# A change to a kernel

A Trainium2 kernel in raw Bass. Each change is traced through the code before it is run; then its result is given, and at the end why.

## The inputs

From the reference program:

~~~python
D_MODEL = 1024
BATCH = 1
SEQ = 1024
DEPTH = 2
DEC_BATCH = 8
DEC_SEQ = 1
PAST_LEN = 4096
PAGE_SIZE = 128
MIX_W = D_MODEL
MLA_V = 128
MLA_W = D_MODEL // 2
MLA_HEADS = MLA_W // MLA_V
MLA_NOPE = 128
MLA_ROPE = 64
MLA_QK = MLA_NOPE + MLA_ROPE
Q_LORA = (3 * D_MODEL) // 8
KV_LORA = D_MODEL // 4
ROPE_THETA = 10000.0
ATTN_SCALE = MLA_QK ** -0.5
Q_BLOCK = 128
RWKV_W = D_MODEL // 4
RWKV_HEAD = 64
RWKV_HEADS = RWKV_W // RWKV_HEAD
DECAY_LORA = 64
ICLR_LORA = 64
SHIFT_W = 3 * RWKV_W + DECAY_LORA + ICLR_LORA
GN_EPS = 64e-5
GM_W = D_MODEL // 4
GM_GROUPS = 4
GM_GROUP_W = GM_W // GM_GROUPS
CHUNK = 128
IN_SPLITS = (Q_LORA, KV_LORA, MLA_ROPE, MLA_W, SHIFT_W, RWKV_W, GM_W, GM_W, GM_W)
IN_W = Q_LORA + KV_LORA + MLA_ROPE + MLA_W + SHIFT_W + RWKV_W + 3 * GM_W
RMS_EPS = 1e-6
kernel_name = "hybrid_mla_rwkv7_gmlp_step"
F32 = jnp.float32
~~~

The reference program's inputs, by name, type and shape:

~~~text
x_prompt: float32 [1, 1024, 1024]
x_sample: float32 [8, 1, 1024]
c_prompt: float32 [1, 1024]
c_sample: float32 [8, 1024]
cache_ckv: float32 [2, 320, 128, 256]
cache_kpe: float32 [2, 320, 128, 64]
page_table: int32 [8, 32]
state_wkv: float32 [2, 8, 4, 64, 64]
state_shift: float32 [2, 8, 896]
w_ada: float32 [2, 1024, 3072]
b_ada: float32 [2, 3072]
norm_pre_g: float32 [2, 1024]
norm_post_g: float32 [2, 1024]
w_in: float32 [2, 1024, 3136]
q_norm_g: float32 [2, 384]
kv_norm_g: float32 [2, 256]
w_uq: float32 [2, 384, 4, 192]
w_uk: float32 [2, 256, 4, 128]
w_uv: float32 [2, 256, 4, 128]
rw_mu: float32 [2, 896]
rw_w0: float32 [2, 256]
rw_w_decay_up: float32 [2, 64, 256]
rw_a0: float32 [2, 256]
rw_w_a_up: float32 [2, 64, 256]
rw_k_k: float32 [2, 256]
rw_k_a: float32 [2, 256]
rw_r_k: float32 [2, 4, 64]
rw_lnx_g: float32 [2, 256]
rw_lnx_b: float32 [2, 256]
gm_ln_g: float32 [2, 256]
gm_ln_b: float32 [2, 256]
gm_w_s: float32 [2, 4, 128, 128]
gm_b_s: float32 [2, 4, 128]
w_out: float32 [2, 1024, 1024]
~~~

## The kernel

This version passes the check below. Parts that the changes do not touch are left out, as marked.

~~~python
import itertools
from contextlib import ExitStack
import numpy as np
import concourse.bass as bass
from concourse import mybir
F32 = mybir.dt.float32
I32 = mybir.dt.int32
ALU = mybir.AluOpType
ACT = mybir.ActivationFunctionType
AX = mybir.AxisListType
P = 128
D = 1024
KT = D // P
S = 1024
NS = 8
T = S + NS
NT = S // P
DEPTH = 2
# ... lines 19 to 21 left out
PAGES, PAGE = 32, 128
# ... lines 23 to 26 left out
CH = T // 3
# ... lines 28 to 39 left out
BLOCKS = ([(f"q{i}", i * 128, 128) for i in range(3)]
# ... lines 41 to 44 left out
          + [(f"gg{i}", 2880 + i * 128, 128) for i in range(2)]
# ... lines 46 to 48 left out
def constants():
# ... lines 50 to 74 left out
    for t in range(9):
        pos = (t * P + i if t < NT else np.full(P, PAGES * PAGE)).astype(np.float32)
        ang = pos[:, None] * inv[None, :]
# ... lines 78 to 81 left out
def bass_hybrid_trunk(nc, a):
    with ExitStack() as ctx:
# ... lines 84 to 94 left out
        PB = ctx.enter_context(nc.psum_tensor("PB", [P, 8, 512], F32))
        R0 = sb("R0", [P, 8 * T])
        R1 = sb("R1", [P, 4096])
        RB = sb("RB", [P, 25792])
        R2, R3 = RB[:, 0:10 * T], RB[:, 10 * T:10 * T + 15416]
        R4 = sb("R4", [P, 7 * (T + 1)])
        WUQ = sb("WUQ", [P, 2304])
        CST = sb("CST", [P, NCONST])
        cT = sb("cT", [P, KT, 9])
        vec = sb("vec", [P, NV_])
        modT = sb("modT", [P, 24, 9])
        sc1 = sb("sc1", [P, KT, 9])
# ... lines 107 to 120 left out
        sm2 = sb("sm2", [P, 176])
# ... lines 122 to 125 left out
        mixT = R0[:].rearrange("p (k t) -> p k t", t=T)
        hT = R2[:, 0:8 * T].rearrange("p (k t) -> p k t", t=T)
        xt = RB[:, 8 * T:8 * T + 9 * D].rearrange("p (t d) -> p t d", d=D)
# ... lines 129 to 161 left out
        ORD = [0, 1, 2, 3, 4, 5, 8, 6, 7]
        rows = lambda t: P if t < NT else NS
        LAST = ORD[8]
        EDGE = ["s_vec", "s_mw0", "s_mw1", "s_mw2", "s_mw3", "s_x", "s_xh", "shift_full", "mw_used", "am_done", "mt_full", "mod_ready",
                "ss_done", "ms_ready", "rx_ready", "xn_ready", "tr_full", "tr_act", "tr_dve", "cp_ready", "s_y0", "s_y1", "s_y2",
                "om_full", "om_done", "mn_full", "mn_done", "cs_done", "vr_full", "ve_done", "sd_done", "gn_done", "o_full", "os_done",
                "om_ready", "or_ready", "ot_done", "y_done", "s_wo0", "s_wo1", "s_wo2", "s_wo3", "s_wo4", "s_gate", "s_or", "s_uv", "clear_done"]
# ... lines 169 to 192 left out
        def shift_weights(sp, m, k, to):
            sp.dma_start(to, a["w_ada"][m:m + 1, :, k, 0:2048].rearrange("o p c -> (o p) c")).then_inc(s_mw[k // 2], 16)
        def first_weights(sp, m):
            sp.dma_start(wkv_in, a["w_kv"][m:m + 1].rearrange("o p (k c) -> (o p) k c", k=KT)).then_inc(s_wkv, 16)
            for i in range(2):
                sp.dma_start(ring[:, i], a["w_in"][m:m + 1, :, i].rearrange("o p k c -> (o p) k c")).then_inc(win_in[i], 16)
            for k in range(KT):
# ... lines 200 to 202 left out
        def shifts(pe, k, w):
            for n in range(4):
                mm = pe.matmul(PB[32 * n:32 * n + 32, 5, :], cP[:, k, :], w[:, n * 512:(n + 1) * 512],
                               start=(k == 0), stop=(k == KT - 1), skip_group_check=True)
            return mm
        def turn_rows(pe, hf, k):
            for j in range(4):
                tr = pe.transpose(PB[:, TB[k % 4], j * P:(j + 1) * P], xt[:, hf * 4 + j, k * P:(k + 1) * P], ident)
            tr.then_inc(tr_full, 1)
        def turn_sample(pe):
            for k in range(KT):
                pe.transpose(PB[:, 4, k * NS:(k + 1) * NS], xt[0:NS, NT, k * P:(k + 1) * P], ident[0:NS, 0:NS])
# ... lines 215 to 235 left out
        def scaled_rows(dve, t):
            n = rows(t)
            dve.tensor_scalar(xt[0:n, t, :], xt[0:n, t, :], rx[0:n, t:t + 1], None, ALU.mult).then_inc(xn_ready, 1)
        first_ada = ada + [R0[:, 4128:6176], R0[:, 6176:8224]]
        with nc.Block() as block:
            @block.sync
            def _(sp):
                sp.dma_start(cT[:], a["cT"]).then_inc(s_c, 16)
                sp.dma_start(xt[:, 0:4, :], a["x_prompt"][0:512].rearrange("(t p) d -> p t d", p=P)).then_inc(s_x, 16)
                sp.dma_start(CST[:], a["consts"]).then_inc(s_xh, 16)
                sp.dma_start(xt[:, 4:8, :], a["x_prompt"][512:1024].rearrange("(t p) d -> p t d", p=P)).then_inc(s_xh, 16)
                sp.dma_start(xt[0:NS, NT, :], a["x_sample"]).then_inc(s_xh, 16)
                for k in range(KT):
# ... lines 249 to 254 left out
            def _(pe):
# ... lines 256 to 263 left out
                for k in range(KT):
# ... lines 265 to 271 left out
                for k in range(KT):
# ... lines 273 to 285 left out
            def _(dve):
# ... lines 287 to 293 left out
                dve.tensor_scalar(ms, ss, 1.0 / D, 1e-6, ALU.mult, ALU.add).then_inc(ms_ready, 1)
# ... lines 295 to 310 left out
            def _(act):
# ... lines 312 to 315 left out
                for t in ORD:
# ... lines 317 to 319 left out
                    sq = act.activation((RB[0:n, t * D:(t + 1) * D] if t < NT else RB[0:n, 17472:17472 + D]), xt[0:n, t, :], ACT.Square, accum_out=ss[0:n, t:t + 1])
                sq.then_inc(ss_done, 1)
                for k in range(KT):
# ... lines 323 to 333 left out
        for layer in range(DEPTH):
            lay = slice(layer, layer + 1)
# ... lines 336 to 398 left out
            def load(sp, q, freed=0):
                regs = [sp.alloc_register(f"page{layer}_{q}_{j}") for j in range(8)]
# ... lines 401 to 422 left out
            last32 = slice(T - 32, T)
# ... lines 424 to 432 left out
            rows = lambda t: P if t < NT else NS
            cols = lambda t: slice(t * P, t * P + rows(t))
            chunk = lambda c: slice(c * CH, (c + 1) * CH)
            pairbank = lambda x, s: PB[:, 3 * s + x, 0:QT]
            def part(b, hf, s):
                n, lo = BLOCKS[b][0], hf * HT + s * QT
# ... lines 439 to 441 left out
                if n[0] == "g":
                    return mixT[:, f, lo:lo + QT]
# ... lines 444 to 446 left out
            JOBS = [("gv", 8), ("gvs", 0)] + [("gv", t) for t in range(8)] \
# ... lines 448 to 452 left out
            NI = NT * H
# ... lines 454 to 459 left out
            X = RB[:, 15464:15464 + 4 * T].rearrange("p (i t) -> p i t", t=T)
# ... lines 461 to 463 left out
            Lr, rL, mxr, nbr = (sm2[:, o:o + 32] for o in (0, 32, 64, 96))
            cmid, cend, e0 = (sm2[:, o:o + 2 * NCH].rearrange("p (f i) -> p f i", f=2) for o in (64, 96, 128))
            decs = sm2[:, 160:176].rearrange("p (f i) -> p f i", f=2)
# ... lines 467 to 479 left out
            halves = [(j, hf) for j in range(len(JOBS)) for hf in range(2) if JOBS[j][0] != "gvs"]
            halves[-3], halves[-2] = halves[-2], halves[-3]
            def feed(n):
                for _ in range(n):
                    j, hf = halves.pop(0)
                    plan.append(("F", j, hf))
                    if hf:
                        plan.append(("E", j, 0))
                    if hf and JOBS[j + 1:] and JOBS[j + 1][0] == "gvs":
# ... lines 489 to 495 left out
            left = len(halves) - 36
# ... lines 497 to 534 left out
            for t in range(NT):
# ... lines 536 to 542 left out
            assert not halves
            with nc.Block() as block:
                @block.sync
                def _(sp):
# ... lines 547 to 557 left out
                    for i in range(4, len(BLOCKS)):
# ... lines 559 to 566 left out
                        if i == 2 * NPAIR - 1:
                            sp.wait_ge(ckv_fin, 9)
                            sp.dma_start(a["ckv"][lay, 0:S].rearrange("o (t p) c -> p (o t) c", p=P), kvraw[:, 0:NT, 0:KVL]).then_inc(s_out, 16)
                            sp.dma_start(a["ckv"][lay, S:T].rearrange("o p c -> (o p) c"), kvraw[0:NS, NT, 0:KVL]).then_inc(s_out, 16)
                            sp.wait_ge(kpe_fin, 1)
                            sp.dma_start(a["kpe"][lay, 0:S].rearrange("o (t p) c -> p (o t) c", p=P), kpeo[:, 0:NT, 0:RP]).then_inc(s_out, 16)
                            sp.dma_start(a["kpe"][lay, S:T].rearrange("o p c -> (o p) c"), kpeo[0:NS, NT, 0:RP]).then_inc(s_out, 16)
# ... lines 574 to 596 left out
                def _(pe):
# ... lines 598 to 608 left out
                    def pair(m):
                        i, j = 2 * m, 2 * m + 1
                        W0, W1 = ring[:, i % 4], ring[:, j % 4]
                        pe.wait_ge(win_in[i % 4], 16 * (i // 4 + 1))
                        for s in range(2):
                            if m:
                                pe.wait_ge(st_act, 4 * m - 1 + s)
                            product(W0[:, 0:4], B11, 0, s, True).then_inc(st_full, 1)
                        pe.wait_ge(sum_done, 2 * m + 2)
                        for s in range(2):
                            if m:
                                pe.wait_ge(st_dve, 10 * m - 3 + s)
                            product(S2, T2, 1, s, True).then_inc(st_full, 1)
                        for s in range(2):
                            pe.wait_ge(st_act, 4 * m + 1 + s)
                            product(W0[:, 4:8], B21, 0, s, False).then_inc(st_full, 1)
                        for s in range(2):
                            pe.wait_ge(st_dve, 10 * m + 1 + s)
                            product(W1[:, 0:4], T3, 1, s, False).then_inc(st_full, 1)
                        if m == 0:
                            pe.wait_ge(gate_done, 1)
                        for s in range(2):
                            if m:
                                pe.wait_ge(st_dve, 10 * m - 1 + s)
                            product(S1, T1, 2, s, True).then_inc(st_full, 1)
                        pe.wait_ge(win_in[j % 4], 16 * (j // 4 + 1))
                        for s in range(2):
                            pe.wait_ge(st_dve, 10 * m + 3 + s)
                            product(W1[:, 4:8], T4, 1, s, False).then_inc(st_full, 1)
                        pe.wait_ge(sum_done, 2 * m + 3)
                        for s in range(2):
                            pe.wait_ge(st_dve, 10 * m + 5 + s)
                            product(S4, B22, 2, s, False).then_inc(st_full, 1)
                    pe.wait_ge(s_wkv, 16)
                    for t in range(9):
                        free_small("kv", t)
                        for k in range(KT):
                            if t < NT:
                                mm = pe.matmul(smlbank("kv", t)[:, 0:KVW], hT[:, k, cols(t)], wkv_in[:, k, :],
                                               start=(k == 0), stop=(k == KT - 1))
# ... lines 649 to 664 left out
                    pe.wait_ge(s_gw, 16 * KT)
                    for k in range(KT):
                        for c in range(4):
                            mm = pe.matmul(PB[32 * c:32 * c + 32, 5, 0:256], cP[:, k, :], gwt[k][:, c * 256:(c + 1) * 256],
                                           start=(k == 0), stop=(k == KT - 1), skip_group_check=True)
# ... lines 670 to 695 left out
                    def q_rotary(t):
                        free_small("qp", t)
                        for k in range(3):
                            mm = pe.matmul(smlbank("qp", t)[0:rows(t), 0:256], qd[:, k, cols(t)], wuq[:, k, 512:768],
# ... lines 700 to 708 left out
                    for m in range(NPAIR):
                        pair(m)
# ... lines 711 to 776 left out
                    for t in range(8):
# ... lines 778 to 780 left out
                        for k in range(2):
                            mm = pe.matmul(smlbank("v", t), ckvT[:, k, cols(t)], wuv[:, k, :], start=(k == 0), stop=(k == 1))
                        mm.then_inc(sm_full, 1)
                    def project(j, hf):
                        n, c = JOBS[j]
                        if hf == 0:
# ... lines 787 to 793 left out
                        for k in range(4 * hf, 4 * hf + 4):
                            if n == "gv":
                                w2 = ring[:, 0:2, k, :]
                                if c < NT:
                                    mm = pe.matmul(jobbank(j)[:, 0:256].rearrange("p (w c) -> p w c", w=2), hT[:, k, cols(c)], w2,
                                                   start=(k == 0), stop=(k == KT - 1))
# ... lines 800 to 807 left out
                            else:
                                mm = pe.matmul(jobbank(j)[:, 0:CH], ring[:, blkno[n] % 4, k, :], hT[:, k, chunk(c)],
                                               start=(k == 0), stop=(k == KT - 1))
                        if hf == 1:
# ... lines 812 to 885 left out
                    def sample_rows():
                        pe.wait_ge(z_done0, NT - 1)
# ... lines 888 to 918 left out
                def _(act):
                    def full(n):
                        act.wait_ge(big_full, bigno[n] + 1)
                    def latent_square(t):
                        act.wait_ge(kv_done, t + 1)
                        return act.activation(R0[:, 6 * T + (t % 8) * KVL:6 * T + (t % 8 + 1) * KVL], kvraw[:, t, 0:KVL], ACT.Square, accum_out=sskv[:, t:t + 1])
# ... lines 925 to 932 left out
                    def after(m):
# ... lines 934 to 937 left out
                        for b in (2 * m, 2 * m + 1):
                            n = BLOCKS[b][0]
                            f = int(n[-1])
                            if n[0] == "q":
                                act.activation(qsq[:, f, :], qd[:, f, :], ACT.Square)
                                act.activation(qd[:, f, :], qd[:, f, :], ACT.Identity, scale=vec[:, V_QN + f:V_QN + f + 1]).then_inc(qg_done, 1)
                            elif n[0] == "g":
                                act.activation(mixT[:, f, :], mixT[:, f, :], ACT.Silu).then_inc(qg_done, 1)
# ... lines 946 to 966 left out
                    def leave(j):
# ... lines 968 to 972 left out
                        if n[:2] == "rw":
                            to, fn = pT[:, f, 1 + c * CH:1 + (c + 1) * CH], ACT.Identity
                        elif n[:2] == "gu":
                            to, fn = uT[:, f, chunk(c)], ACT.Identity
                        elif n[:2] == "gg":
                            to, fn = mixT[:, 6 + f, chunk(c)], ACT.Identity
                        else:
                            to, fn = mixT[:, 4 + f, chunk(c)], ACT.Silu
                        act.activation(to, jobbank(j)[:, 0:CH], fn).then_inc(pj_free[j % 2], 1)
                    def exps(n):
# ... lines 983 to 990 left out
                        act.activation(pbuf(n), sbank(n), ACT.Exp, bias=nbr[:, n:n + 1], scale=scq[:, i:i + 1],
                                       accum_out=Lr[:, n:n + 1]).then_inc(ex_done, 1)
# ... lines 993 to 1001 left out
                    def unit(w, f, c):
# ... lines 1003 to 1009 left out
                        else:
                            to, v = (X, V_W0) if w == "w" else (A2, V_A0)
                            act.activation(to[:, f, chunk(c)], x, ACT.Sigmoid, bias=vec[:, v + f:v + f + 1]).then_inc(rr_done, 1)
# ... lines 1013 to 1022 left out
                    for what, n, x in plan:
# ... lines 1024 to 1035 left out
                        elif what == "sq":
                            act.wait_ge(mx_done, 2 + n)
                            act.activation(A2[:, n, :], q_(2 + n), ACT.Square, scale=vec[:, V_KK + n:V_KK + n + 1]).then_inc(ts_done, 1)
# ... lines 1039 to 1046 left out
                        elif what == "silu":
                            act.activation(mixT[:, 6 + n, :], mixT[:, 6 + n, :], ACT.Silu).then_inc(ea_done, 1)
                @block.gpsimd
                def _(pool):
# ... lines 1051 to 1097 left out
                    for f in range(2):
                        pool.wait_ge(ea_done, f + 5)
                        pool.tensor_tensor(mixT[:, 6 + f, :], mixT[:, 6 + f, :], uT[:, f, :], ALU.mult).then_inc(b_done, 1)
                @block.vector
                def _(dve):
# ... lines 1103 to 1116 left out
                    def pair(m):
                        i, j = 2 * m, 2 * m + 1
                        for s in range(2):
                            dve.wait_ge(st_act, 4 * m + 1 + s)
                            dve.wait_ge(st_full, 14 * m + 3 + s)
                            dve.tensor_tensor(part(i, 1, s), pairbank(1, s), part(j, 0, s), ALU.add).then_inc(st_dve, 1)
                        for s in range(2):
                            dve.wait_ge(st_full, 14 * m + 7 + s)
                            dve.tensor_tensor(part(j, 1, s), pairbank(1, s), part(j, 0, s), ALU.add).then_inc(st_dve, 1)
                        dve.drain()
                        for s in range(2):
                            dve.wait_ge(st_full, 14 * m + 9 + s)
                            dve.tensor_tensor(part(j, 1, s), pairbank(2, s), part(j, 1, s), ALU.add).then_inc(st_dve, 1)
                        if m + 1 < NPAIR:
                            weight_sums(m + 1)
                        for s in range(2):
                            dve.wait_ge(st_full, 14 * m + 11 + s)
                            dve.tensor_tensor(part(j, 0, s), pairbank(1, s), part(j, 0, s), ALU.add).then_inc(st_dve, 1)
                        for s in range(2):
                            dve.wait_ge(st_full, 14 * m + 13 + s)
                            dve.tensor_tensor(part(i, 1, s), pairbank(2, s), part(i, 1, s), ALU.add).then_inc(st_dve, 1)
                        if m + 1 < NPAIR:
                            last_sum(m + 1)
                    dve.memset(kvraw[:, 8, :], 0.0)
                    for t in range(9):
# ... lines 1142 to 1152 left out
                        if t < NT:
# ... lines 1154 to 1159 left out
                    for m in range(NPAIR):
                        pair(m)
                        if m == 0:
                            full("kvs", 0)
                            dve.tensor_copy(kvraw[0:NS, NT, :], smlbank("kvs", 0)[0:NS, 0:KVW]).then_inc(sm_free, 1)
# ... lines 1165 to 1209 left out
                    def turned(t):
                        full("qt", t)
                        to = slice(64 * (t % 2), 64 * (t % 2) + 64)
                        for w in range(2):
                            op = dve.tensor_copy(qpeT[to, :, w, t // 2, :], smlbank("qt", t)[64 * w:64 * w + 64, 0:256].rearrange("p (f c) -> p f c", f=2))
# ... lines 1215 to 1222 left out
                    for t in range(9):
                        full("kt", t)
                        k3 = smlbank("kt", t)[:, 0:384].rearrange("p (j c) -> p j c", j=3)
                        dve.tensor_copy(ckvT[:, :, cols(t)], k3[:, 0:2, 0:rows(t)])
                        if t == 8:
                            dve.tensor_copy(knt[:], k3[:, :, 0:NS])
                        dve.tensor_copy(kpeT[:, cols(t)], k3[:, 2, 0:rows(t)]).then_inc(sm_free, 1)
# ... lines 1230 to 1250 left out
                    def leave(j):
# ... lines 1252 to 1255 left out
                        if (n, t) == ("gv", NT):
# ... lines 1257 to 1259 left out
                        if n == "gvs":
                            t = NT
# ... lines 1262 to 1269 left out
                    def rows_normal(g):
                        dve.wait_ge(pw_done, 3)
                        for t in range(3 * g, 3 * g + 3):
                            last = dve.tensor_scalar(vraw[:, t, :], vraw[:, t, :], mv[:, t, 0:1], rv[:, t:t + 1], ALU.subtract, ALU.mult)
                        if g == 2:
                            last.then_inc(vn_dve, 1)
# ... lines 1276 to 1290 left out
                    def gated(u):
# ... lines 1292 to 1294 left out
                        m = mixT[:, h, i * P:(i + 2) * P]
# ... lines 1296 to 1351 left out
                    def mixing(t):
# ... lines 1353 to 1357 left out
                        dve.tensor_tensor(mixT[:, 6:8, cols(t)], mixT[:, 6:8, cols(t)], zt[:, t % 2], ALU.mult)
                    def sample_rows():
                        dve.wait_ge(z_full0, NT + 1)
# ... lines 1361 to 1364 left out
                        dve.tensor_tensor(mixT[:, 6:8, S:T], mixT[:, 6:8, S:T], zt[:, 0, :, 0:NS], ALU.mult)
# ... lines 1366 to 1466 left out
            gp = sm2[:, 80:152].rearrange("p (k c) -> p k c", c=9)
# ... lines 1468 to 1471 left out
            wo = RB[:, 0:8 * D].rearrange("p (k c) -> p k c", c=D)
# ... lines 1473 to 1477 left out
            mx16, L16, mxm = (sm2[:, o:o + 16] for o in (0, 16, 32))
            Lo2, mxo, fw, gl2, w2 = (sm2[:, o:o + 2] for o in (48, 50, 52, 54, 56))
            m1, nM, gl, rw, nmb = (sm2[:, o:o + 1] for o in (58, 59, 60, 61, 62))
            eo, we = (sm2[0:32, o:o + 1] for o in (64, 65))
            mxa, mxb = sm2[:, 74:75], sm2[:, 75:76]
            gm1, g128 = wsT[0:1, 2, 0:32], wsT[0:1, 1, :]
            sc_ = lambda h: PB[:, 2 * (h % 2):2 * (h % 2) + 2, 0:256]
            hp = (slice(0, 64), slice(64, 128))
# ... lines 1486 to 1493 left out
            DVE_PAIR = (
                "T02 T03 T04 MA T05 T06 H0 LV T07 T08 T09 Y1 T10 MX0 T11 G0 T12 D H1 Y2 T13 T14 T15 G1 T16 Y3 T17 T18 "
# ... lines 1496 to 1524 left out
            with nc.Block() as block:
                @block.sync
                def _(sp):
# ... lines 1528 to 1551 left out
                    sp.dma_start(wo[:, 0], dram("w_out")[:, 0]).then_inc(s_wo[0], 16)
                    sp.wait_ge(kt_used, NB * (NH - 1))
                    sp.dma_start(wo[:, 1], dram("w_out")[:, 1]).then_inc(s_wo[1], 16)
# ... lines 1555 to 1562 left out
                def _(pe):
                    qp = [slice(32 * q, 32 * q + 32) for q in range(4)]
                    heads = [(d, d // 2, d % 2, w) for d in range(4) for w in range(2)]
                    def prepare(p, n):
# ... lines 1567 to 1569 left out
                        at = lambda c, lo=0, w=HC: slice(p * P + c * HC + lo, p * P + c * HC + lo + w)
                        at1 = lambda c: slice(p * P + c * HC + 1, p * P + c * HC + HC + 1)
# ... lines 1572 to 1680 left out
                    for h, what, g in PE_PLAN:
# ... lines 1682 to 1721 left out
                        elif what == "WP":
                            pe.wait_ge(xe_done, NH - 1)
                            pe.wait_ge(s_wo[g], 16)
                            for hf in range(2):
                                pe.matmul(PB[:, hf, :], mixT[:, g, 0:P], wo[:, g, hf * 512:(hf + 1) * 512], start=(g == 0), stop=False)
                        elif what == "GT":
                            pe.wait_ge(st_done, 1)
                            for k in range(KT):
# ... lines 1730 to 1749 left out
                def _(act):
# ... lines 1751 to 1793 left out
                    for h, what, g in ACT_PLAN:
# ... lines 1795 to 1799 left out
                        elif what == "EX":
# ... lines 1801 to 1803 left out
                            act.activation(prb.rearrange("p (s q c) -> p q s c", s=8, q=2), sc_(h).rearrange("p q (s c) -> p q s c", s=8),
                                           ACT.Exp, bias=nmb, scale=SCALE, accum_out=L16[:, h:h + 1]).then_inc(xe_done, 1)
# ... lines 1806 to 1818 left out
                        elif what == "RT":
                            act.activation(sm2[:, 152:153], ones[:, 0:1], ACT.Sqrt)
# ... lines 1821 to 1825 left out
                def _(pool):
# ... lines 1827 to 1830 left out
                    def rowsum(to):
# ... lines 1832 to 1835 left out
                        then_next(pool.tensor_tensor(to.unsqueeze(2), stm[:, :, 0:1], stm[:, :, 1:2], ALU.add))
# ... lines 1837 to 1851 left out
                def _(dve):
# ... lines 1853 to 1869 left out
                    def prepare(p, n):
# ... lines 1871 to 1886 left out
                        elif n == "D":
# ... lines 1888 to 1950 left out
                            dve.tensor_reduce(Lo2, L16.rearrange("p (b f) -> p f b", f=2), AX.X, ALU.add)
                            dve.drain()
                            dve.wait_ge(cb_exp, 1)
                            dve.tensor_tensor(gl2, Lo2, fw, ALU.mult)
                            dve.drain()
                            dve.tensor_reduce(gl, gl2, AX.X, ALU.add)
                            dve.drain()
                            dve.tensor_tensor(gl[0:32], gl[0:32], eo, ALU.add).then_inc(cb_done, 1)
                        elif what == "FC" and g == 5:
                            dve.wait_ge(cb_full, 3)
                            dve.reciprocal(rw, PB[:, 5, 258:259])
                            dve.drain()
                            dve.tensor_scalar(w2, fw, rw, None, ALU.mult)
                            dve.tensor_tensor(we, eo, rw[0:32], ALU.mult)
                            dve.drain()
                            dve.wait_ge(ol_full, 1)
                            dve.wait_ge(s_kn, 16 * NS)
                            dve.tensor_scalar(osb, PB[:, 7, 0:KVL], w2[:, 0:1], None, ALU.mult)
                            dve.drain()
                            dve.scalar_tensor_tensor(osb, PB[:, 7, KVL:2 * KVL], w2[:, 1:2], osb, ALU.mult, ALU.add)
                            dve.drain()
                            dve.scalar_tensor_tensor(osb[0:32], knB, we, osb[0:32], ALU.mult, ALU.add).then_inc(os_ready, 1)
                        elif what == "FC" and g == 6:
                            dve.wait_ge(os_full, 1)
                            dve.tensor_copy(olat[:].rearrange("p r h b -> p r b h"), PB[:, 5, 0:64].rearrange("p (r b h) -> p r b h", r=2, h=H))
            s_y = [sem(f"s_y{i}") for i in range(3)]
            clear_done = sem("clear_done")
            om_full = sem("om_full")
            om_done = sem("om_done")
            mn_full = sem("mn_full")
            mn_done = sem("mn_done")
            cs_done = sem("cs_done")
            vr_full = sem("vr_full")
            ve_done = sem("ve_done")
            sd_done = sem("sd_done")
            gn_done = sem("gn_done")
            o_full = sem("o_full")
            os_done = sem("os_done")
            om_ready = sem("om_ready")
            or_ready = sem("or_ready")
            ot_done = sem("ot_done")
            y_done = sem("y_done")
            gg = R1[:, 1280:2304]
            gs = R1[0:NS, 2304:3328]
            csq = R1[:, 3328:3328 + 2 * CH].rearrange("p (s c) -> p s c", s=2)
            otmp = RB[:, 17472:19520].rearrange("p (s c) -> p s c", s=2)
            sqd = WUQ[:, 0:1024]
            sqx = WUQ[:, 1024:2048]
            sdv = RB[:, 21568:21568 + 2 * CH].rearrange("p (s c) -> p s c", s=2)
# ... lines 2000 to 2005 stand in the diff
            more = layer + 1 < DEPTH
            passing = [x for n, x in made.items() if n not in EDGE and n != "s_c"]
            late_ada = ada + ada[0:2]
            with nc.Block() as block:
                @block.sync
                def _(sp):
                    sp.dma_start(wo[:, 2:4], dram("w_out")[:, 2:4]).then_inc(s_wo[2], 16)
                    sp.dma_start(wo[:, 6:8], dram("w_out")[:, 6:8]).then_inc(s_wo[3], 16)
                    sp.dma_start(wo[:, 4:6], dram("w_out")[:, 4:6]).then_inc(s_wo[4], 16)
                    rows9 = a["scr"].rearrange("v b c -> (v b c)").rearrange("(r c) -> r c", c=D)[2:11]
                    sp.dma_start(gg, rows9[0:1].broadcast_to([P, D])).then_inc(s_gate, 16)
                    sp.dma_start(gs, rows9[1:9]).then_inc(s_gate, 16)
                    old = a["x_stream"][layer] if layer else None
                    sp.dma_start(xt[:, 0:NT, :], (old[0:S] if layer else a["x_prompt"]).rearrange("(t p) d -> p t d", p=P)).then_inc(s_x, 16)
                    sp.dma_start(xt[0:NS, NT, :], old[S:T] if layer else a["x_sample"]).then_inc(s_x, 16)
                    for t in ORD:
                        i = pos[t]
# ... lines 2023 to 2028 stand in the diff
                            for k in range(6):
                                shift_weights(sp, layer + 1, k, late_ada[k])
                            vectors(sp, layer + 1)
                        if more and i == 7:
                            sp.wait_ge(mw_used, 1)
                            for k in range(6, KT):
                                shift_weights(sp, layer + 1, k, late_ada[k])
                    if more:
                        sp.wait_ge(clear_done, 1)
                        sp.wait_ge(shift_full, 1)
# ... lines 2039 to 2045 stand in the diff
                        f, c = GU[u]
                        if u >= 2:
                            pe.wait_ge(mn_done, u - 1)
                        if u >= 4:
                            pe.wait_ge(om_done, 1)
                        pe.matmul(PB[:, 4 + u % 2, 0:CH], half, A3[:, f, c * CH:(c + 1) * CH], start=True, stop=True).then_inc(mn_full, 1)
                    def var(u):
                        if u >= 2:
                            pe.wait_ge(ve_done, u - 1)
                        pe.wait_ge(cs_done, u + 1)
                        pe.matmul(PB[:, 6 + u % 2, 0:CH], half, csq[:, u % 2, :], start=True, stop=True).then_inc(vr_full, 1)
                    def project(t, ks):
                        n = rows(t)
                        if t == 1 and ks[0] == 0:
                            pe.wait_ge(om_done, 1)
                        if t >= 2 and ks[0] == 0:
                            pe.wait_ge(ot_done, t - 1)
                        if 4 in ks:
                            pe.wait_ge(gn_done, 2 * ((min((t + 1) * P, T) - 1) // CH) + 2)
                        for k in ks:
                            if t == 0:
                                pe.wait_ge(s_wo[wo_part(k)], 16)
                            for hf in range(2):
                                mm = pe.matmul(PB[0:n, 2 * (t % 2) + hf, :], mixT[:, k, cols(t)], wo[:, k, hf * 512:(hf + 1) * 512],
                                               start=(k == 0), stop=(k == 5))
                        if 5 in ks:
                            mm.then_inc(o_full, 1)
                    mean(0)
                    mean(1)
                    var(0)
                    var(1)
                    mean(2)
                    mean(3)
                    pe.wait_ge(s_or, 16)
                    for f in range(2):
                        pe.transpose(PB[:, 3, f * NS:(f + 1) * NS], orow[:, f * P:(f + 1) * P], ident[0:NS, 0:NS])
                    pe.wait_ge(s_uv, 16)
                    for h in range(H):
                        for r in range(2):
                            mm = pe.matmul(PB[:, 2, h * NS:(h + 1) * NS], wuv2[:, r, h * P:(h + 1) * P], olat[:, r, h, :], start=(r == 0), stop=(r == 1))
                    mm.then_inc(om_full, 1)
                    project(0, [2, 3])
                    var(2)
                    var(3)
                    project(0, [6, 7])
                    project(1, [0, 1, 2, 3])
                    project(0, [4, 5])
                    project(1, [6, 7, 4, 5])
                    mean(4)
                    mean(5)
                    project(2, [0, 1, 2, 3, 6, 7])
                    var(4)
# ... lines 2098 to 2104 stand in the diff
                            pe.wait_ge(gn_done, 6)
                            for k in range(KT):
                                for c in range(4):
                                    mm = pe.matmul(PB[32 * c:32 * c + NS, 4, 0:256], mixT[:, k, S:T], wo[:, k, c * 256:(c + 1) * 256],
                                                   start=(k == 0), stop=(k == KT - 1), skip_group_check=True)
                            mm.then_inc(o_full, 1)
                            if more:
                                pe.wait_ge(mn_done, 6)
                                pe.wait_ge(cp_ready, 1)
                                pe.wait_ge(s_mw[0], 32)
                                shifts(pe, 0, late_ada[0])
                                shifts(pe, 1, late_ada[1]).then_inc(mw_used, 1)
                    if more:
                        for k in range(2, KT):
                            if k % 2 == 0:
                                pe.wait_ge(s_mw[k // 2], 32)
                            mm = shifts(pe, k, late_ada[k])
                        mm.then_inc(shift_full, 1)
                        pe.wait_ge(ot_done, pos[6] + 1)
                        pe.wait_ge(ve_done, 6)
                        pe.wait_ge(xn_ready, 4)
                        for k in range(KT):
                            if k >= 4:
                                pe.wait_ge(tr_act if k % 2 == 0 else tr_dve, (k - 4) // 2 + 1)
                            turn_rows(pe, 0, k)
                            if k == 3:
                                turn_modulation(pe)
                        pe.wait_ge(os_done, pos[NT] + 1)
                        pe.wait_ge(xn_ready, 9)
                        for k in range(KT):
                            pe.wait_ge(tr_act if k % 2 == 0 else tr_dve, k // 2 + 3)
                            turn_rows(pe, 1, k)
                            if k == 3:
                                turn_sample(pe)
                @block.scalar
                def _(act):
                    def square(u):
                        f, c = GU[u]
                        act.wait_ge(mn_done, u + 1)
                        if u >= 2:
                            act.wait_ge(vr_full, u - 1)
                        act.activation(csq[:, u % 2, :], A3[:, f, c * CH:(c + 1) * CH], ACT.Square).then_inc(cs_done, 1)
                    def root(u):
                        act.wait_ge(ve_done, u + 1)
                        act.activation(sdv[:, u % 2, :], sdv[:, u % 2, :], ACT.Sqrt).then_inc(sd_done, 1)
                    def sums(t):
                        n = rows(t)
                        act.wait_ge(o_full, pos[t] + 1)
                        if t == NT:
# ... lines 2154 to 2159 stand in the diff
                        act.wait_ge(y_done, pos[e] + 1)
                        act.activation(sqx[0:rows(e), :], xt[0:rows(e), e, :], ACT.Square, accum_out=ss[0:rows(e), e:e + 1]).then_inc(ss_done, 1)
                    square(0)
                    square(1)
                    for u in (0, 1):
                        root(u)
                    for u in (2, 3):
                        square(u)
                    for u in (2, 3):
                        root(u)
                    for i, t in enumerate(ORD):
                        if i and more:
                            follow(ORD[i - 1])
                        sums(t)
                        if i == 1:
                            for u in (4, 5):
                                square(u)
                            for u in (4, 5):
                                root(u)
                    if more:
                        follow(LAST)
                        act.wait_ge(shift_full, 1)
                        act.activation(am, PB[:, 5, :], ACT.Identity).then_inc(am_done, 1)
                        act.wait_ge(mod_ready, 1)
                        act.drain()
                        for hf in range(2):
                            for k in (0, 2, 4, 6):
                                act.wait_ge(tr_full, 8 * hf + k + 1)
                                act.activation(hT[:, k, 512 * hf:512 * hf + 512], PB[:, TB[k % 4], :], ACT.Identity,
                                               bias=modT[:, k, 0:1], scale=sc1[:, k, 0:1]).then_inc(tr_act, 1)
                @block.gpsimd
                def _(pool):
                    def inverse_root(e):
                        pool.wait_ge(ms_ready, pos[e] + 1)
                        pool.tensor_tensor(rx[0:rows(e), e:e + 1], ms[0:rows(e), e:e + 1], mhalf[0:rows(e), 0:1], ALU.pow).then_inc(rx_ready, 1)
                    if more:
                        pool.dma_reset(span(passing))
                        pool.sem_clear(span(passing)).then_inc(clear_done, 1)
                    for t in ORD:
# ... lines 2199 to 2205 stand in the diff
                @block.vector
                def _(dve):
                    def centre(u):
                        f, c = GU[u]
                        x = A3[:, f, c * CH:(c + 1) * CH]
                        dve.wait_ge(mn_full, u + 1)
                        dve.scalar_tensor_tensor(x, PB[:, 4 + u % 2, 0:CH], -1.0 / 64, x, ALU.mult, ALU.add).then_inc(mn_done, 1)
                    def variance(u):
                        dve.wait_ge(vr_full, u + 1)
                        dve.tensor_scalar(sdv[:, u % 2, :], PB[:, 6 + u % 2, 0:CH], 1.0 / 64, 64e-5, ALU.mult, ALU.add).then_inc(ve_done, 1)
                    def finish(u):
                        f, c = GU[u]
                        cc = slice(c * CH, (c + 1) * CH)
                        x, sd = A3[:, f, cc], sdv[:, u % 2, :]
                        dve.wait_ge(sd_done, u + 1)
                        dve.reciprocal(sd, sd)
                        dve.drain()
                        dve.tensor_tensor(x, x, sd, ALU.mult)
                        dve.drain()
                        dve.tensor_scalar(x, x, vec[:, V_LG + f:V_LG + f + 1], vec[:, V_LB + f:V_LB + f + 1], ALU.mult, ALU.add)
                        dve.drain()
                        dve.tensor_tensor(x, x, q_(f)[:, cc], ALU.add)
                        dve.drain()
# ... lines 2229 to 2245 stand in the diff
                        dve.tensor_copy(cP[:, :, 0:9], cT[:]).then_inc(cp_ready, 1)
                    centre(0)
                    centre(1)
                    variance(0)
                    variance(1)
                    centre(2)
                    centre(3)
                    finish(0)
                    dve.wait_ge(om_full, 1)
                    dve.tensor_copy(A3[:, :, S:T], PB[:, 3, 0:2 * NS].rearrange("p (f c) -> p f c", f=2))
                    dve.tensor_tensor(mixT[:, 0:4, S:T], mixT[:, 0:4, S:T], PB[:, 2, 0:H * NS].rearrange("p (h c) -> p h c", h=H), ALU.mult)
                    dve.drain().then_inc(om_done, 1)
                    finish(1)
                    variance(2)
                    variance(3)
                    finish(2)
                    finish(3)
                    def mean_square(e):
                        m = rows(e)
                        dve.wait_ge(ss_done, pos[e] + 1)
                        dve.tensor_scalar(ms[0:m, e:e + 1], ss[0:m, e:e + 1], 1.0 / D, 1e-6, ALU.mult, ALU.add).then_inc(ms_ready, 1)
                    def normalised(t):
                        dve.wait_ge(rx_ready, pos[t] + 1)
                        dve.wait_ge(s_y[pos[t] % 3], 16 * (pos[t] // 3 + 1))
                        scaled_rows(dve, t)
                    leave(0)
                    for i in range(1, 9):
                        if more:
                            mean_square(ORD[i - 1])
                        leave(ORD[i])
                        if more and i >= 3:
                            normalised(ORD[i - 3])
                        if i == 1:
                            centre(4)
                            centre(5)
                            variance(4)
                            variance(5)
                            finish(4)
                            finish(5)
                    if more:
                        normalised(ORD[6])
                        normalised(ORD[7])
                        mean_square(LAST)
                        normalised(LAST)
                        modulate(dve)
                        for hf in range(2):
                            for k in (1, 3, 5, 7):
                                dve.wait_ge(tr_full, 8 * hf + k + 1)
                                dve.tensor_scalar(hT[:, k, 512 * hf:512 * hf + 512], PB[:, TB[k % 4], :], sc1[:, k, 0:1], modT[:, k, 0:1],
                                                  ALU.mult, ALU.add).then_inc(tr_dve, 1)
                        sample_modulated(dve)
SHAPES = {
    "x_stream": (DEPTH + 1, T, D), "ckv": (DEPTH, T, KVL), "kpe": (DEPTH, T, RP), "wkv_p": (DEPTH, P, 2, 64),
    "wkv_s": (DEPTH, P, 1024), "shift": (DEPTH, P, 7, NS + 1), "vchunk_p": (DEPTH, P, 256), "vchunk_s": (DEPTH, NS, 256),
}
def layout(i):
# ... lines 2302 to 2310 left out
    return {
        "consts": constants(),
        "x_prompt": f("x_prompt")[0], "x_sample": f("x_sample")[:, 0],
        "cT": np.concatenate([f("c_prompt"), f("c_sample")]).reshape(9, KT, P).transpose(2, 1, 0),
# ... lines 2315 to 2331 left out
def results(r):
    x, ckv, kpe = r["x_stream"], r["ckv"], r["kpe"]
# ... lines 2334 to 2351 left out
~~~

## The check

Each version is built for the chip and then run in the instruction-level simulator with its race detector on. The run must end, and the outputs must be finite and agree with the reference within bounds. A version can fail by a data race, a semaphore race, a deadlock, NaN or inf, wrong values, a read of memory that it has not written, or a refusal by the build. The simulator fills memory that was never written with NaN and refuses most reads of bytes that still belong to an earlier tile.

## Change 1, to the kernel above

~~~diff
--- before.py
+++ after.py
@@ -2000,6 +2000,7 @@
             o8 = R1[0:NS, 0:1024]
             pos = {t: i for i, t in enumerate(ORD)}
             oss, oms, ors = sm2[:, 0:9], sm2[:, 9:18], sm2[:, 18:27]
+            osl = sm2[:, 27:28]
             GU = [(f, c) for c in range(3) for f in range(2)]
             pair = lambda t: PB[:, 2 * (t % 2):2 * (t % 2) + 2, :].rearrange("p b c -> p (b c)")
             cols = lambda t: slice(t * P, t * P + rows(t))
@@ -2023,6 +2024,12 @@
                         sp.wait_ge(y_done, i + 1)
                         if i >= 3:
                             sp.wait_ge(s_y[i % 3], 16 * (i // 3))
+                        if t == LAST and not more:
+                            for hf in range(2):
+                                hc = slice(hf * 512, (hf + 1) * 512)
+                                sp.wait_ge(y_done, i + 1 + hf)
+                                sp.dma_start(a["x_stream"][layer + 1, cols(t), hc], xt[:, t, hc]).then_inc(s_y[i % 3], 16)
+                            continue
                         sp.dma_start(a["x_stream"][layer + 1, cols(t)], xt[0:rows(t), t, :]).then_inc(s_y[i % 3], 16)
                         if more and i == 1:
                             sp.wait_ge(gn_done, 6)
@@ -2039,7 +2046,7 @@
                         sp.wait_ge(o_full, 9)
                         first_weights(sp, layer + 1)
                     for i in range(3):
-                        sp.wait_ge(s_y[i], 48)
+                        sp.wait_ge(s_y[i], 48 if more or i < 2 else 64)
                 @block.tensor
                 def _(pe):
                     def mean(u):
@@ -2098,7 +2105,14 @@
                     var(5)
                     project(2, [4, 5])
                     for t in ORD[3:]:
-                        if t < NT:
+                        if t == LAST and not more:
+                            pe.wait_ge(ot_done, t - 1)
+                            for hf in range(2):
+                                for k in range(KT):
+                                    mm = pe.matmul(PB[:, 2 * (t % 2) + hf, :], mixT[:, k, cols(t)], wo[:, k, hf * 512:(hf + 1) * 512],
+                                                   start=(k == 0), stop=(k == KT - 1))
+                                mm.then_inc(o_full, 1)
+                        elif t < NT:
                             project(t, [0, 1, 2, 3, 6, 7, 4, 5])
                         else:
                             pe.wait_ge(mn_done, 6)
@@ -2154,6 +2168,12 @@
                             for c in range(4):
                                 act.activation(o8[:, c * 256:(c + 1) * 256], PB[32 * c:32 * c + NS, 4, 0:256], ACT.Identity)
                             act.drain()
+                        if t == LAST and not more:
+                            for hf in range(2):
+                                act.wait_ge(o_full, pos[t] + 1 + hf)
+                                to = oss[:, t:t + 1] if hf == 0 else osl
+                                act.activation(sqd[:, hf * 512:(hf + 1) * 512], PB[:, 2 * (t % 2) + hf, :], ACT.Square, accum_out=to).then_inc(os_done, 1)
+                            return
                         act.activation(sqd[0:n, :], o8 if t == NT else pair(t)[0:n, :], ACT.Square, accum_out=oss[0:n, t:t + 1]).then_inc(os_done, 1)
                         act.drain()
                     def follow(e):
@@ -2199,7 +2219,7 @@
                         n = rows(t)
                         if pos[t] and more:
                             inverse_root(ORD[pos[t] - 1])
-                        pool.wait_ge(om_ready, pos[t] + 1)
+                        pool.wait_ge(om_ready, pos[t] + (2 if t == LAST and not more else 1))
                         pool.tensor_tensor(ors[0:n, t:t + 1], oms[0:n, t:t + 1], mhalf[0:n, 0:1], ALU.pow).then_inc(or_ready, 1)
                     if more:
                         inverse_root(LAST)
@@ -2229,17 +2249,32 @@
                         dve.tensor_tensor(mixT[:, 4 + f, cc], mixT[:, 4 + f, cc], x, ALU.mult).then_inc(gn_done, 1)
                     def leave(t):
                         n = rows(t)
-                        dve.wait_ge(os_done, pos[t] + 1)
-                        dve.tensor_scalar(oms[0:n, t:t + 1], oss[0:n, t:t + 1], 1.0 / D, 1e-6, ALU.mult, ALU.add).then_inc(om_ready, 1)
-                        dve.wait_ge(or_ready, pos[t] + 1)
-                        g = gg if t < NT else gs
+                        e = pos[t]
+                        last = t == LAST and not more
+                        tmp = otmp[0:n, e % 2, :]
                         if t == 0:
                             dve.wait_ge(s_gate, 32)
-                        dve.scalar_tensor_tensor(otmp[0:n, pos[t] % 2, :], o8 if t == NT else pair(t)[0:n, :], ors[0:n, t:t + 1], g, ALU.mult, ALU.mult).then_inc(ot_done, 1)
-                        dve.drain()
+                        dve.wait_ge(os_done, e + 1)
+                        dve.tensor_scalar(oms[0:n, t:t + 1], oss[0:n, t:t + 1], 1.0 / D, 1e-6, ALU.mult, ALU.add).then_inc(om_ready, 1)
+                        if last:
+                            halves = [slice(0, 512), slice(512, 1024)]
+                            dve.tensor_tensor(tmp[:, halves[0]], PB[:, 2 * (t % 2), :], gg[:, halves[0]], ALU.mult)
+                            dve.wait_ge(os_done, e + 2)
+                            dve.drain()
+                            dve.scalar_tensor_tensor(oms[:, t:t + 1], osl, 1.0 / D, oms[:, t:t + 1], ALU.mult, ALU.add).then_inc(om_ready, 1)
+                            dve.tensor_tensor(tmp[:, halves[1]], PB[:, 2 * (t % 2) + 1, :], gg[:, halves[1]], ALU.mult).then_inc(ot_done, 1)
+                        else:
+                            dve.tensor_tensor(tmp, o8 if t == NT else pair(t), gs if t == NT else gg, ALU.mult).then_inc(ot_done, 1)
+                        dve.wait_ge(or_ready, e + 1)
                         if t == 0:
                             dve.wait_ge(s_x, 32)
-                        dve.tensor_tensor(xt[0:n, t, :], otmp[0:n, pos[t] % 2, :], xt[0:n, t, :], ALU.add).then_inc(y_done, 1)
+                        if last:
+                            dve.drain()
+                            for hc in halves:
+                                dve.scalar_tensor_tensor(xt[:, t, hc], tmp[:, hc], ors[:, t:t + 1], xt[:, t, hc], ALU.mult, ALU.add).then_inc(y_done, 1)
+                        else:
+                            dve.drain()
+                            dve.scalar_tensor_tensor(xt[0:n, t, :], tmp, ors[0:n, t:t + 1], xt[0:n, t, :], ALU.mult, ALU.add).then_inc(y_done, 1)
                     if more:
                         dve.memset(cP, 0.0)
                         dve.drain()
~~~

### Trace

1. The hunks in order.
- Hunk 1: new name `osl = sm2[:, 27:28]`, one fp32 column.
- Hunk 2 (sync): for `t == LAST and not more`, the store of `xt[:, t]` becomes two 512-column DMAs; waits on `y_done`, increments `s_y[i % 3]`.
- Hunk 3 (sync): the final wait on `s_y[2]` becomes 64 in the last layer.
- Hunk 4 (PE): the last tile's projection runs bank by bank, `k` from 0 to 7, with two `o_full` increments, behind `ot_done`.
- Hunk 5 (ScalarE): two Square instructions, one per bank, accumulating into `oss[:, t]` and `osl`; two `os_done` increments; early `return`.
- Hunk 6 (GpSimd): the `om_ready` wait rises by one for the last tile.
- Hunk 7 (VectorE `leave`): for every tile and both layers, the gate product into `otmp` and its `ot_done` increment move ahead of the `or_ready` wait; `ors` moves to the final add; the last tile works in halves.

2. Numbers. `ORD = [0,1,2,3,4,5,8,6,7]`, so `LAST = 7`, `pos[8] = 6`, `pos[6] = 7`, `pos[7] = 8`. The special path runs in layer 1 only. Tile 7 uses banks 2 and 3, `otmp` slot 0 and `s_y[2]`.

3. `osl`. It follows `ors = sm2[:, 18:27]` without overlap. Column 27 lies in `L16` (16:32) and `Lr` (0:32), names of earlier blocks; `oss`, `oms` and `ors` lie in `Lr` too; no printed line of this block uses those names. The writer is the `hf == 1` Square, which brings `os_done` to 10, and the reader stands behind `dve.wait_ge(os_done, e + 2)` = 10.

4. Counts in layer 1.
- `o_full`: eight tiles give 8, the halves 9 and 10; ScalarE waits 9, then 9 and 10.
- `os_done`: 8, then 9 and 10; VectorE waits 9 and 10.
- `om_ready`: 8, then 9 and 10; GpSimd waits `8 + 2` = 10 and brings `or_ready` to 9; VectorE waits `e + 1` = 9.
- `y_done`: 8, then 9 and 10; sync waits 9 and 10.
- `s_y[2]`: trips i = 2 and 5 give 32, the two half stores 64, matching hunk 3. At i = 8 the wait `16 * (8 // 3)` = 32 precedes both. Only the full 64 is awaited afterwards, so two DMAs sharing the semaphore meet no partial wait.
Every wait is reachable. In layer 0 each semaphore still receives one increment per tile.

5. Does the PE overwrite banks 2 and 3 early? `pe.wait_ge(ot_done, t - 1)` = 6 is the increment of `leave(5)` (position 5), the last reader of those banks. That increment still sits on the instruction that reads `pair(t)`, and it follows the `os_done` wait, so ScalarE's read of tile 5 is also complete. Tile 6 waits 5, met by `leave(4)`, the previous user of banks 0 and 1. Tile 2 waits 1, tile 3 waits 2. The earlier increment therefore frees only what has been read.

6. Operands of the PE branch: the dropped wait on `gn_done` was already passed on this queue, by `pe.wait_ge(gn_done, 6)` at tile 8, and so were the waits on `s_wo`, by the `t == 0` waits in `project` and, for k = 0 and 1, by `pe.wait_ge(s_wo[g], 16)` in the `WP` steps of the block before. Each bank holds one group, `start` at k = 0, `stop` at k = 7, 512 fp32 columns.

7. Bank conflicts for tile 7. The Trainium skill, page "PSUM — Partial Sum Buffer", states that two engines on one bank and quadrant collide, reads included. ScalarE reads bank 2 after `o_full` 9 while the PE writes bank 3. VectorE reads bank 2 after `os_done` 9 while ScalarE reads bank 3 after `o_full` 10. VectorE reads bank 3 after `os_done` 10. Concurrent pairs always sit on different banks. Each new VectorE instruction has at most one PSUM input and writes SBUF.

8. ScalarE neighbours. The two Squares write disjoint halves of `sqd` and different accumulator columns. The previous writer of `sqd`, `sums(6)`, ends in `act.drain()`. The `return` skips a drain, and with `more` false nothing follows on that engine.

9. Same-engine hazards on VectorE, last tile. The Trainium skill, page "VectorE: DVE Perf Modes", warns that a read after a write on one engine needs ordering. `oms[:, 7]` is written by `tensor_scalar` and reread only after `dve.drain()`. `tmp` halves are read after the second `dve.drain()`. GpSimd reads `oms[:, 7]` only at `om_ready` 10, carried by the second write. The two final adds touch disjoint columns of `xt`.

10. Same-engine hazards, ordinary tile. The old drain after the `otmp` write is replaced by the drain in the `else` branch, between write and read. Slot `e % 2` is read by the final add of trip e and rewritten in trip e + 2; the drain of trip e + 1 lies between them. For e = 8 the write to slot 0 follows the drain of `leave(6)` (e = 7), which retires the read of e = 6. The `s_gate` wait precedes the first read of `gg` and `gs`, and `s_x` at 32 precedes the first `xt` read.

11. Shapes. `pair(t)` lost `[0:n]`, but it is used only for t < 8, where n = 128. For t = 8, `tmp`, `o8`, `gs` and the `xt[0:8]` slice are all 8 × 1024 from partition 0, and `ors[0:8]` is one column on the same partitions. `o8` is written before the Square that raises `os_done` to 7, with a drain between. The half stores move 128 × 512 on both sides.

12. Does the earlier `ot_done` release anything else in layer 0? `pe.wait_ge(ot_done, pos[6] + 1)` = 8 guards transposes into `PB[:, TB[k % 4]]`; the bank reads of tile 6 are complete at 8, and `xn_ready` 4 guards `xt`. `TB` and `turn_modulation` are left out. A cycle is also excluded: `leave(t)` raises `om_ready` before waiting on `or_ready`, and GpSimd's `inverse_root` of the previous tile needs `mean_square`, issued ahead of `leave`.

13. Values. The old form is (psum × ors) × g + x, the new one (psum × g) × ors + x, equal up to fp32 rounding. For tile 7, `oms` = oss/D + 1e-6 + osl/D, the full mean square with one epsilon.

14. Weighing. Counts agree on all five semaphores, bank ownership is disjoint at each moment, and each new read has an ordered writer; no fault is found to rank. The riskiest new access is VectorE's read of bank 2 while ScalarE reads bank 3, closed by `dve.wait_ge(os_done, e + 1)`, with bank 3 closed by `dve.wait_ge(os_done, e + 2)`. The reread of `oms[:, 7]` comes next, closed by `dve.drain()`. The version is expected to pass.

Verdict before the run: it passes the check (chance of passing: 88 in 100).

### Result

The version passed the check. It also gave the right result on a Trainium2 chip.

## Why change 1 passed

A near version failed with a data race:

~~~text
PsumBankConflict: PSUM bank conflict (core 0): Activation READ(PB) and the earlier DVE READ(PB) both use PSUM bank 0, partitions 0-31, and nothing orders them: the earlier instruction is DVE instruction #1003 and engine Activation is only synchronized with DVE instructions through #992.
Prior Instruction I-11006 : DVE TensorTensor wait:S[o_full]>=1 out=[dt.float32@RB_set+17472:[[25792, 128], [1, 1024]]] in=[dt.float32@PB_set:[[4096, 128], [1, 1024]], dt.float32@R1_set+1280:[[4096, 128], [1, 1024]]] op=AluOpType.mult  update:S[ot_done]++1
[cut]
~~~

From that version to this one (the hunks that bear on the fault; 3 others are left out):

~~~diff
--- before.py
+++ after.py
@@ -2258,26 +2255,21 @@
                         if t == 0:
                             dve.wait_ge(s_gate, 32)
-                        if t == NT:
-                            dve.wait_ge(os_done, e + 1)
-                            dve.tensor_tensor(tmp, o8, gs, ALU.mult).then_inc(ot_done, 1)
-                        elif last:
-                            for hf in range(2):
-                                dve.wait_ge(o_full, e + 1 + hf)
-                                dve.tensor_tensor(tmp[:, hf * 512:(hf + 1) * 512], PB[:, 2 * (t % 2) + hf, :], gg[:, hf * 512:(hf + 1) * 512], ALU.mult)
-                        else:
-                            dve.wait_ge(o_full, e + 1)
-                            dve.tensor_tensor(tmp, pair(t), gg, ALU.mult).then_inc(ot_done, 1)
                         dve.wait_ge(os_done, e + 1)
                         dve.tensor_scalar(oms[0:n, t:t + 1], oss[0:n, t:t + 1], 1.0 / D, 1e-6, ALU.mult, ALU.add).then_inc(om_ready, 1)
                         if last:
+                            halves = [slice(0, 512), slice(512, 1024)]
+                            dve.tensor_tensor(tmp[:, halves[0]], PB[:, 2 * (t % 2), :], gg[:, halves[0]], ALU.mult)
                             dve.wait_ge(os_done, e + 2)
                             dve.drain()
                             dve.scalar_tensor_tensor(oms[:, t:t + 1], osl, 1.0 / D, oms[:, t:t + 1], ALU.mult, ALU.add).then_inc(om_ready, 1)
+                            dve.tensor_tensor(tmp[:, halves[1]], PB[:, 2 * (t % 2) + 1, :], gg[:, halves[1]], ALU.mult).then_inc(ot_done, 1)
+                        else:
+                            dve.tensor_tensor(tmp, o8 if t == NT else pair(t), gs if t == NT else gg, ALU.mult).then_inc(ot_done, 1)
                         dve.wait_ge(or_ready, e + 1)
                         if t == 0:
                             dve.wait_ge(s_x, 32)
                         if last:
-                            for hf in range(2):
-                                hc = slice(hf * 512, (hf + 1) * 512)
+                            dve.drain()
+                            for hc in halves:
                                 dve.scalar_tensor_tensor(xt[:, t, hc], tmp[:, hc], ors[:, t:t + 1], xt[:, t, hc], ALU.mult, ALU.add).then_inc(y_done, 1)
                         else:
~~~

The place most likely to break is `leave(t)`. There the gate product reads the projection's PSUM banks on VectorE, and `sums(t)` squares the same banks on ScalarE. The rule comes from the Trainium skill, page "PSUM — Partial Sum Buffer": two engines on one bank and quadrant at once collide, reads against reads included.

In this version `dve.wait_ge(os_done, e + 1)` stands before the product, so ScalarE's Square of that tile has completed. For tile 7 of the last layer, bank 2 is read after `os_done` reaches 9. Bank 3 is read after `dve.wait_ge(os_done, e + 2)`, which is 10.

The near version released the product with `dve.wait_ge(o_full, e + 1)`, the same count that releases ScalarE, and placed the `os_done` wait after it. The message names that instruction: I-11006, a DVE TensorTensor with `wait:S[o_full]>=1` that reads 1024 PSUM columns, writes `RB_set+17472` (`otmp` slot 0), takes `R1_set+1280` (`gg`) and raises `ot_done`. That is `leave(0)`. The line of the Activation read is cut. In the printed code it is the Square in `sums(0)`: ScalarE's next read of bank 0, in `sums(2)`, follows the `mn_done` wait of `square(4)`, which VectorE meets only after `leave(0)`. Message and skill page agree. The near version on a chip: not run.

The passing kernel read `pair(t)` behind the same `os_done` wait. Since `ot_done` is raised after that wait, `pe.wait_ge(ot_done, t - 1)` also covers ScalarE's read.

The trace in hindsight. Steps 7 and 14 decided it: they put VectorE's reads of banks 2 and 3 behind `os_done` 9 and 10. The near version failed on an ordinary tile, bank 0, where the trace named the same wait only in step 5, while checking the PE's reuse of banks.



Step 12 rested on left-out lines, `TB` and `turn_modulation`. The pass in the simulator and the right result on the chip settle that doubt for this version.

To carry over. When a VectorE read of a PSUM bank is moved earlier while ScalarE reads the same bank, check that it still waits on ScalarE's completion semaphore and not only on the matmul's. Two reads of one bank and quadrant on two engines, released by the same matmul increment with nothing else to order them, are unordered and can collide on the bank.
